# A change to a kernel

A Trainium2 kernel in raw Bass. Each change is traced through the code before it is run; then its result is given, and at the end why.

## The inputs

From the reference program:

~~~python
D_MODEL = 1024
BATCH = 1
SEQ = 512
DEPTH = 2
DEC_BATCH = 1
DEC_SEQ = 512
PAST_LEN = 128
MLA_HEADS = 8
MLA_NOPE = 64
MLA_ROPE = 32
MLA_V = 64
Q_LORA = 256
KV_LORA = 128
ROPE_THETA = 10000.0
Q_BLOCK = 128
GDN_HEADS = 8
GDN_DK = 64
GDN_DV = 64
CONV_WIDTH = 3
CHUNK = 64
D_FF = -(-8 * D_MODEL // (3 * 256)) * 256
NORM_EPS = 1e-6
MIX_WIDTH = MLA_HEADS * MLA_V + GDN_HEADS * GDN_DV
QKV_CH = GDN_HEADS * (2 * GDN_DK + GDN_DV)
IN_SPLITS = (Q_LORA, KV_LORA, MLA_ROPE, QKV_CH, GDN_HEADS * GDN_DV, 2 * GDN_HEADS, 2 * GDN_HEADS)
IN_COLS = sum(IN_SPLITS)
IN_SPLIT_POINTS = tuple(int(v) for v in np.cumsum(IN_SPLITS)[:-1])
kernel_name = "hymba_mla_gdn_bidir_encoder"
_drawn_inputs = setup_inputs
def setup_inputs(seed: int = 0) -> dict:
    key = jax.random.key(seed)
    ks = jax.random.split(key, 20)
    f32 = jnp.float32
    def w(k, shape, fan_in):
        return jax.random.normal(k, shape, f32) * (fan_in ** -0.5)
    def gain(k, shape):
        return 1.0 + 0.02 * jax.random.normal(k, shape, f32)
    dt = jnp.exp(jax.random.uniform(ks[12], (DEPTH, 2, GDN_HEADS), f32, math.log(1e-3), math.log(1e-1)))
    return {
        "x_prompt": jax.random.normal(ks[0], (BATCH, SEQ, D_MODEL), f32),
        "x_sample": jax.random.normal(ks[1], (DEC_BATCH, DEC_SEQ, D_MODEL), f32),
        "norm_attn": gain(ks[2], (DEPTH, D_MODEL)),
        "w_in": w(ks[3], (DEPTH, D_MODEL, IN_COLS), D_MODEL),
        "q_norm": gain(ks[4], (DEPTH, Q_LORA)),
        "w_q_up": w(ks[5], (DEPTH, Q_LORA, MLA_HEADS * (MLA_NOPE + MLA_ROPE)), Q_LORA),
        "kv_norm": gain(ks[6], (DEPTH, KV_LORA)),
        "w_kv_up": w(ks[7], (DEPTH, KV_LORA, MLA_HEADS * (MLA_NOPE + MLA_V)), KV_LORA),
        "conv_w": w(ks[8], (DEPTH, CONV_WIDTH, QKV_CH), CONV_WIDTH),
        "a_log": jnp.log(jax.random.uniform(ks[9], (DEPTH, 2, GDN_HEADS), f32, 1.0, 16.0)),
        "dt_bias": dt + jnp.log(-jnp.expm1(-dt)),
        "gdn_norm": gain(ks[10], (DEPTH, GDN_DV)),
        "w_out": w(ks[11], (DEPTH, MIX_WIDTH, D_MODEL), MIX_WIDTH),
        "norm_ffn": gain(ks[13], (DEPTH, D_MODEL)),
        "w_gate": w(ks[14], (DEPTH, D_MODEL, D_FF), D_MODEL),
        "w_up": w(ks[15], (DEPTH, D_MODEL, D_FF), D_MODEL),
        "w_down": w(ks[16], (DEPTH, D_FF, D_MODEL), D_FF),
        "norm_final": gain(ks[17], (D_MODEL,)),
    }
def setup_inputs(seed=0):
    import zlib
    import numpy as np
    out = dict(_drawn_inputs(seed))
    spreads = {}
    factors = {'q_norm': 8.0, 'kv_norm': 8.0, 'gdn_norm': 3.859, 'norm_ffn': 2.701, 'norm_final': 2.867}
    for name, (base, spread) in spreads.items():
        noise = np.random.default_rng([zlib.crc32(name.encode()), seed]).standard_normal(out[name].shape)
        drawn = base * np.exp(spread * noise) if base else spread * noise
        out[name] = __import__('jax').numpy.asarray(drawn.astype(out[name].dtype))
    for name, factor in factors.items():
        out[name] = (out[name] * factor).astype(out[name].dtype)
    return out
~~~

## The kernel

This version passes the check below. Parts that the changes do not touch are left out, as marked.

~~~python
from contextlib import ExitStack
import numpy as np
import concourse.bass as bass
from concourse import mybir
F32 = mybir.dt.float32
F32R = mybir.dt.float32r
ALU = mybir.AluOpType
ACT = mybir.ActivationFunctionType
AX_X = mybir.AxisListType.X
P = 128
D = 1024
KD = D // P
S = 512
NSEQ = 2
DEPTH = 2
HEADS = 8
NOPE, ROPE, DV = 64, 32, 64
QK = NOPE + ROPE
Q_LORA, KV_LORA = 256, 128
FF = 2816
NF = FF // P
EPS = 1e-6
ATT_SCALE = float(QK) ** -0.5
CH = 64
NCH = S // CH
PAIRS = HEADS // 2
SW = PAIRS * CH
BD = PAIRS * P
LEVELS = 6
DOWN_K = (8, 7, 7)
W_IN, W_Q, W_KV, W_OUT, W_GU, W_DOWN = 20, 2, 2, KD, 2 * NF, 3 * KD
B_Q = W_IN
B_KV = B_Q + W_Q
B_OUT = B_KV + W_KV
B_GU = B_OUT + W_OUT
B_DOWN = B_GU + W_GU
BLOCKS = B_DOWN + W_DOWN
BW = KD * P
T_Q = W_IN
T_KN = T_Q + HEADS
T_V = T_KN + HEADS
T_OUT = T_V + S // P
T_GU = T_OUT + KD
T_DOWN = T_GU + 2 * NF
TILES = T_DOWN + KD
L_LAT, L_Y, L_FFN, L_A = KD, KD + 3, KD + 7, 2 * KD + 7
SPLITS = L_A + NF
TMPS = L_A
N_FFN, SUMS = 1, 2
Q_FFN, SQUARES = KD, 2 * KD
PT_QLAT, PT_KVLAT, PT_MISC, PT_Q, PT_K, PT_V, PT_Z = 0, 2, 3, 4, 8, 12, 16
LAT_SQ_AT, LAT_SUM_AT = 6, 10
ROW_B = 32
C_NF, C_QN, C_KVN, C_CONV, C_DT, C_ALOG, C_GN = 0, 8, 10, 11, 47, 48, 49
NPAR = 50
def constants():
    t = np.arange(CH)
    cols, at = [], {}
    def add(name, m):
        full = np.zeros((P, m.shape[1]), np.float32)
        full[:m.shape[0]] = m
        at[name] = (sum(c.shape[1] for c in cols), m.shape[1])
        cols.append(full)
    def two(m):
        return np.kron(np.eye(2), m)
# ... lines 66 to 72 left out
    add("upto0", np.tile(le, (2, 1)))
    add("upto1", np.tile(ge, (2, 1)))
    add("eye_pair", np.tile(np.eye(CH), (2, 1)))
# ... lines 76 to 100 left out
def build(nc, xT, w_in, w_q, w_kv, w_out, w_gu, w_down, par, gains, const, out):
    _, at = constants()
    with ExitStack() as ctx:
# ... lines 104 to 106 left out
        def take(name, shape, dt=F32):
            nonlocal pos
            n = int(np.prod(shape[1:]))
            assert pos + n <= total, (name, pos + n, total)
            t = nc.alloc_sbuf_tensor_at(name, shape, dt, offset=base + 4 * pos)
            pos += (n + 7) // 8 * 8
            return t
        X = take("X", [P, NSEQ, KD, S])
# ... lines 115 to 120 left out
        C = take("C", [P, const.shape[1]])
        PAR = take("PAR", [P, NPAR])
        GAIN = take("GAIN", [P, DEPTH + 1, KD])
        NEGA = take("NEGA", [P, 1])
# ... lines 125 to 129 left out
        PRJ = take("PRJ", [P, W_IN, S])
        O = PRJ[:, 0:4, :]
# ... lines 132 to 135 left out
        LAT = take("LAT", [P, 5, S])
        pos = here
        KH = take("KH", [QK, HEADS, S])
        QH = take("QH", [QK, HEADS, S])
        V = take("V", [P, S // P, HEADS * DV])
        VS = take("VS", [P, 2, S // P, DV])
        here, pos = pos, h_at + PAIRS * S
        RT = take("RT", [P, 2, S])
        pos = here
        pos = work
        PEXP = take("PEXP", [P, 2, S])
        PT = take("PT", [P, S // P, S])
        pos = work
        GT = take("GT", [P, NCH, 16])
        G = take("G", [P, S])
# ... lines 151 to 155 left out
        gdn = []
# ... lines 157 to 179 left out
        SG = take("SG", [P, 2, S])
        def c(name, rows=slice(0, P)):
            a, n = at[name]
            return C[rows, a:a + n]
        def pairs(ap):
            return ap.rearrange("p (q t) -> p q t", q=PAIRS)
        def halves(ap):
            return ap.rearrange("p (q h t) -> p q h t", q=PAIRS, h=2)
        def twice(ap):
            return pairs(ap).unsqueeze(2).to_broadcast([P, PAIRS, 2, CH])
        def spread(ap, n, w=CH):
            return ap.unsqueeze(2).to_broadcast([P, n, w])
        def each(ap, n=PAIRS, w=CH):
            return ap.unsqueeze(1).to_broadcast([P, n, w])
        def tile_of(t, i, rows=slice(0, P)):
            return t[rows, bass.ds(i, 1), :].rearrange("p o t -> p (o t)")
        def x_tile(s, k):
            return X[:, bass.ds(s, 1), k, :].rearrange("p o t -> p (o t)")
        bank = [ctx.enter_context(nc.psum_tensor(f"bank{i}", [P, S], F32)) for i in range(8)]
        ss_bank = bank[7]
        def sem(name):
            return ctx.enter_context(nc.semaphore(name))
# ... lines 202 to 212 left out
        krope_parts, krope_ready = sem("krope_parts"), sem("krope_ready")
        qrope_parts, qrope_ready, qnope_ready = sem("qrope_parts"), sem("qrope_ready"), sem("qnope_ready")
        head_staged = sem("head_staged")
# ... lines 216 to 224 left out
        lat_sq, lat_sum, lat_ln, lat_rstd = sem("lat_sq_ready"), sem("lat_sum_ready"), sem("lat_ln"), sem("lat_rstd_ready")
        head_sq, head_sum, head_ln, head_rstd = (
            sem("head_sq_ready"), sem("head_sum_ready"), sem("head_ln"), sem("head_rstd_ready"))
        gated_step, fin_ready = sem("gated_step"), sem("fin_ready")
        idle = {str(x.engine): sem(f"idle_{i}") for i, x in enumerate((nc.tensor, nc.vector, nc.scalar, nc.gpsimd))}
        per_dir = ("staged kv_staged decay_rhs decay_psum beta_psum decay_exp cols_exp dtm db kbe_qg kk_psum "
                   "mt_at nat_psum kv masked b1_psum y_psum y_ready z_psum zt_psum t_ready tt_ready ks_psum r_ready vn_psum "
                   "vn_ready su_psum o_psum scaled state_new o_added").split()
        gs = [{n: sem(f"{n}{d}") for n in per_dir} for d in range(2)]
        B = [bank[0:3] + bank[6:7], bank[3:6] + bank[7:8]]
        def wait_x(e, it, half):
            for b in range(2):
                e.wait_ge(tile_free[b], it * (TILES // 2) + (half * (T_GU // 2) + 1))
        def wait_tile_out(e, it, t):
            e.wait_ge(tile_free[t % 2], it * (TILES // 2) + (t // 2 + 2))
        def alone(e):
            e.sem_inc(idle[str(e.engine)], 1)
        block = ctx.enter_context(nc.Block())
        @block.sync
        def _(e):
# ... lines 245 to 250 left out
            with e.Fori(0, DEPTH) as L, e.Fori(0, NSEQ) as s:
                it = L * NSEQ + s
                def load(b, slot, src, width):
                    e.wait_ge(w_lo, it * BLOCKS + (b + 1))
                    e.dma_start(Wraw[:, slot, 0:width], src).then_inc(w_loaded[slot], 16)
                def load_pair(i, b0, n, w, width):
                    for j in range(2):
                        load(i + (b0 + j), j, w[bass.ds(L * n + i + j, 1), :, :].rearrange("o p n -> p (o n)"), width)
                def loads(b0, n, w, width, first=0):
                    with e.Fori(first, n // 2) as half:
                        load_pair(half * 2, b0, n, w, width)
# ... lines 262 to 285 left out
        def _(e):
            e.wait_ge(const_loaded, 32)
            e.wait_ge(x_loaded[0], 16)
            def square(inp, q0, k):
                e.wait_ge(sq_used, q0 + (k + 1 + (k == 0)))
                alone(e)
                e.activation(sq[:, k % 2, :], inp, ACT.Square).then_inc(sq_ready, 1)
            def root(n0, n, q0, k, width):
                e.wait_ge(sq_used, q0 + (k + 2))
                e.activation(rstd[:, :], ss_bank[:, :], ACT.Ln, scale=1.0 / width, bias=c("eps"))\
                    .then_inc(ln_ready, 1)
                e.wait_ge(ln_ready, n0 + (n + 2))
                e.activation(rstd[:, :], rstd[:, :], ACT.Exp, scale=-0.5).then_inc(rstd_ready, 1)
            def split_attn(m, k):
                e.wait_ge(tmp_ready, m + (k + 1))
                e.activation(H_hi[:, k, :], tmp[:, k % 2, :], ACT.Copy).then_inc(hi_ready, 1)
# ... lines 302 to 307 left out
            with e.Fori(0, DEPTH) as L, e.Fori(0, NSEQ) as s:
                it = e.snap(L * NSEQ + s)
                n0, q0, l0, m0 = it * SUMS, it * SQUARES, it * SPLITS, it * TMPS
                b0, t0 = it * BLOCKS, it * TILES
                def split_w(b, slot, width, used):
                    e.wait_ge(w_loaded[slot], b0 * 8 + ((b - slot) * 8 + 16))
                    if used is not None:
                        e.wait_ge(used[0], used[1])
                    e.activation(Whi[:, slot, 0:width], Wraw[:, slot, 0:width], ACT.Copy).then_inc(w_hi, 1)
                def after_tile(t):
                    return tile_ready, t0 + (t + 1)
                def split_tmp(l, dst):
                    e.wait_ge(tmp_ready, m0 + (l + 1))
                    e.activation(dst, tmp[:, l % 2, :], ACT.Copy).then_inc(hi_ready, 1)
                split_w(0, 0, BW, (down_part, it * (2 * KD) + 1))
                wait_x(e, it, 0)
                split_w(1, 1, BW, None)
                for t in range(W_IN):
# ... lines 326 to 337 left out
                    elif t == LAT_SUM_AT + 1:
# ... lines 339 to 342 left out
                        e.wait_ge(lat_ln, it * 2 + 2)
                        e.activation(LAT[:, 3:5, :], LAT[:, 3:5, :], ACT.Exp, scale=-0.5).then_inc(lat_rstd, 1)
                    elif t == W_IN - 3:
                        for k in range(2):
# ... lines 347 to 349 left out
                for h in range(HEADS):
                    e.wait_ge(tile_ready, t0 + (T_Q + h + 1))
                    e.activation(QH[0:64, h, :], bank[h % 2][0:64, :], ACT.Copy).then_inc(qnope_ready, 1)
                    if h % PAIRS == PAIRS - 1:
                        split_w(B_KV + h // PAIRS, h // PAIRS, S, None)
                e.wait_ge(krope_parts, it * 3 + 3)
                e.activation(KH[64:96, :, :], RT[64:96, 0:1, :].to_broadcast([ROPE, HEADS, S]), ACT.Copy)\
                    .then_inc(krope_ready, 1)
                split_w(B_OUT, 0, BW, after_tile(T_KN + 7))
                for t in range(T_V, T_V + S // P):
                    e.wait_ge(tile_ready, t0 + (t + 1))
                    e.activation(V[:, t - T_V, :], bank[t % 2][:, :], ACT.Copy).then_inc(tile_free[t % 2], 1)
                split_w(B_OUT + 1, 1, BW, after_tile(T_V + 3))
                def outputs_high(hp):
                    e.wait_ge(pv_done[1], it * PAIRS + hp + 2)
                    alone(e)
                    e.activation(tile_of(H_hi, hp), bank[6][:, :], ACT.Copy).then_inc(yhi_ready, 1)
                def attend(hp, first):
                    for odd in range(2):
                        h4 = (it * HEADS + hp * 2 + odd) * 4
                        def evict(j):
                            e.wait_ge(pt_psum, h4 + (j + 1))
                            e.activation(PT[:, :, j * P:(j + 1) * P],
                                         bank[4 + j % 2][:, :].rearrange("p (k q) -> p k q", k=4), ACT.Copy)\
                                .then_inc(pt_ready, 1)
                        for j in range(4):
                            e.wait_ge(bias_ready, h4 + (j + 1))
                            if j >= 2:
                                e.wait_ge(pt_psum, h4 + (j - 1))
                            e.activation(PEXP[:, j % 2, :], bank[2 + j % 2][:, :], ACT.Exp, bias=stat[:, j, 1:2],
                                         scale=ATT_SCALE, accum_out=stat[:, j, 2:3]).then_inc(exp_ready, 1)
                            if j:
                                evict(j - 1)
                            if j == 1 and not odd and not first:
                                outputs_high(hp - 1)
                        evict(3)
                attend(0, True)
                with e.Fori(1, PAIRS) as hp:
                    attend(hp, False)
                outputs_high(PAIRS - 1)
                e.wait_ge(par_loaded, it * 16 + 16)
                e.wait_ge(g_zero, it + 1)
                e.activation(G2[0:16, 0, :], PRJ[0:16, PT_MISC, :], ACT.Abs, bias=PAR[0:16, C_DT:C_DT + 1])\
                    .then_inc(gate_step, 1)
                e.wait_ge(gate_step, it * 5 + 1)
                e.activation(G2[0:16, 0, :], G2[0:16, 0, :], ACT.Exp, scale=-1.0).then_inc(gate_step, 1)
                e.activation(NEGA[0:16, :], PAR[0:16, C_ALOG:C_ALOG + 1], ACT.Exp).then_inc(gate_step, 1)
                e.activation(G[32:48, :], PRJ[32:48, PT_MISC, :], ACT.Sigmoid).then_inc(gate_step, 1)
# ... lines 398 to 400 left out
                def head_norms(done, n, b0, width):
                    for t in range(n):
                        e.wait_ge(head_sum, it * 12 + (done + t + 1))
                        e.activation(RS8[:, t, :], bank[b0 + t][:, :], ACT.Ln, scale=1.0 / width, bias=c("eps"))\
                            .then_inc(head_ln, 1)
                    for t in range(0, n, 2):
                        e.wait_ge(head_ln, it * 12 + (done + t + 2))
                        e.activation(RS8[:, t:t + 2, :], RS8[:, t:t + 2, :], ACT.Exp, scale=-0.5)\
                            .then_inc(head_rstd, 1)
# ... lines 410 to 415 left out
                def chunk_of(d, n):
                    return (NCH - 1) - n if d else n
                def stage_cols(d, n):
                    for to, fr in ((4, 8), (12, 0)):
                        e.activation(gdn[d]["col"][:, to:to + 4],
                                     GT[:, bass.ds(chunk_of(d, n), 1), fr + d * 4:fr + d * 4 + 4]
                                     .rearrange("p o g -> p (o g)"), ACT.Copy).then_inc(gs[d]["staged"], 1)
                def stage_kq(d, n):
                    for i, t in enumerate((PT_K, PT_Q)):
                        e.activation(gdn[d]["kq"][:, :, i, :], PRJ[:, t:t + PAIRS, bass.ds(chunk_of(d, n) * CH, CH)],
                                     ACT.Copy)
                def stage_diagonal(d, n, nm, t):
                    for h in range(2):
                        rows = slice(h * CH, h * CH + CH)
                        cp = e.activation(halves(gdn[d][nm][:, :])[rows, :, h, :],
                                          PRJ[rows, t:t + PAIRS, bass.ds(chunk_of(d, n) * CH, CH)], ACT.Copy)
                    cp.then_inc(gs[d]["kv_staged"], 1)
                def decays(st):
                    for d in range(2):
                        g, q = gdn[d], gs[d]
                        e.wait_ge(q["decay_psum"], st + 1)
                        e.activation(g["dte"][:, :], B[d][3][:, :], ACT.Exp).then_inc(q["decay_exp"], 1)
                        e.wait_ge(q["beta_psum"], st + 1)
                        e.activation(g["col"][:, 0:4], B[d][1][:, SW:SW + 4], ACT.Exp)
                        e.activation(g["col"][:, 8:12], B[d][1][:, SW + 4:SW + 8], ACT.Exp).then_inc(q["cols_exp"], 1)
                def step(n, last):
                    st = e.snap(it * NCH + n)
                    for l in range(1, LEVELS):
                        for d in range(2):
                            g, q = gdn[d], gs[d]
                            e.wait_ge(q["y_psum"], st * 5 + l)
                            e.activation(g["ys"][:, :], B[d][0][:, :], ACT.Copy).then_inc(q["y_ready"], 1)
                        for d in range(0 if last else 2):
                            g, q = gdn[d], gs[d]
                            if l == 1:
                                e.wait_ge(q["kbe_qg"], st * 2 + 2)
                                alone(e)
                                stage_kq(d, n + 1)
                            elif l == 2:
                                stage_diagonal(d, n + 1, "kc", PT_K)
                            elif l == 4:
                                e.wait_ge(q["scaled"], st + 1)
                                alone(e)
                                stage_cols(d, n + 1)
                            elif l == 5:
                                e.wait_ge(q["zt_psum"], st * 5 + 5)
                                alone(e)
                                stage_diagonal(d, n + 1, "vc", PT_V)
                    for d in range(2):
                        g, q = gdn[d], gs[d]
                        e.wait_ge(q["vn_psum"], st + 1)
                        e.activation(g["vn"][:, :], B[d][1][:, :], ACT.Copy).then_inc(q["vn_ready"], 1)
                    if not last:
                        decays(st + 1)
# ... lines 470 to 517 left out
                def down_w(j, r):
                    b = j * 3 + (B_DOWN + r)
                    if r == 0:
                        used = down_part, it * (2 * KD) + (j * 2 + 1)
                    elif r == 1:
                        used = tile_ready, t0 + (j + T_DOWN)
                    else:
                        used = down_part, it * (2 * KD) + (j * 2 + 2)
                    return b, used
# ... lines 527 to 548 left out
        def _(e):
            e.wait_ge(const_loaded, 32)
            def low_attn(l, k):
                e.wait_ge(hi_ready, l + (k + 1))
                e.tensor_tensor(H_lo[:, k, :], tmp[:, k % 2, :], H_hi[:, k, :].bitcast(F32), ALU.subtract)\
                    .then_inc(lo_ready, 1)
            for k in range(KD):
                low_attn(0, k)
            with e.Fori(0, DEPTH) as L, e.Fori(0, NSEQ) as s:
                it = e.snap(L * NSEQ + s)
                l0, b0, t0 = it * SPLITS, it * BLOCKS, it * TILES
                def low_w(b, slot, width):
                    e.wait_ge(w_hi, b0 + (b + 1))
                    e.tensor_tensor(Wlo[:, slot, 0:width], Wraw[:, slot, 0:width],
                                    Whi[:, slot, 0:width].bitcast(F32), ALU.subtract).then_inc(w_lo, 1)
                def low_tmp(l, parity, dst, hi):
                    e.wait_ge(hi_ready, l0 + (l + 1))
                    e.tensor_tensor(dst, tmp[:, parity, :], hi.bitcast(F32), ALU.subtract).then_inc(lo_ready, 1)
# ... lines 567 to 572 left out
                for k in range(3):
                    low_tmp(L_LAT + k, (L_LAT + k) % 2, QN_lo[:, k, :], QN_hi[:, k, :])
                for j in range(2):
                    low_w(W_IN + j, j, BW)
                for b in range(2):
                    low_w(B_KV + b, b, S)
                for b in range(2):
                    low_w(B_OUT + b, b, BW)
                wait_tile_out(e, it, T_V + 2)
                wait_tile_out(e, it, T_V + 3)
                e.wait_ge(qrope_ready, it * HEADS + HEADS)
                e.wait_ge(qnope_ready, it * HEADS + HEADS)
                alone(e)
                with e.Fori(0, PAIRS) as hp:
                    for odd in range(2):
                        e.wait_ge(pv_done[odd], it * PAIRS + hp + 1)
                        alone(e)
                        e.tensor_copy(RT[0:QK, odd, :], tile_of(QH, hp * 2 + odd, slice(0, QK))).then_inc(head_staged, 1)
                        e.tensor_copy(VS[:, odd, :, :], V[:, :, bass.ds((hp * 2 + odd) * DV, DV)])\
                            .then_inc(head_staged, 1)
                e.wait_ge(ylo_ready, it * PAIRS + PAIRS + 1)
                alone(e)
                e.memset(G[0:48, :], 0.0).then_inc(g_zero, 1)
                e.wait_ge(gate_step, it * 5 + 5)
                e.wait_ge(decay_step, it * 3 + 3)
                alone(e)
                e.memset(O, 0.0).then_inc(o_zero, 1)
                for d in range(2):
                    for n in ("kc", "vc", "st"):
                        ms = e.memset(gdn[d][n][:, :], 0.0)
                    ms.then_inc(gs[d]["state_new"], 1)
                def decay_rhs(st):
                    for d in range(2):
                        g, q = gdn[d], gs[d]
                        e.wait_ge(q["staged"], st * 2 + 2)
                        e.tensor_tensor(pairs(g["rr"][:, 0:SW]), spread(g["col"][:, 12:16], PAIRS),
                                        each(c(f"upto{d}")), ALU.mult).then_inc(q["decay_rhs"], 1)
                        e.tensor_tensor(pairs(g["rr"][:, SW:]), spread(g["col"][:, 4:8], PAIRS),
                                        each(c("eye_pair")), ALU.mult).then_inc(q["decay_rhs"], 1)
                def step(n, last):
                    st = e.snap(it * NCH + n)
                    for l in range(LEVELS):
                        for d in range(2):
                            g, q = gdn[d], gs[d]
                            if l == 0:
                                e.wait_ge(q["mt_at"], st * 2 + 1)
                            elif l == 2:
                                e.wait_ge(q["tt_ready"], st * 6 + 1)
                            elif l > 2:
                                e.wait_ge(q["y_psum"], st * 5 + (l - 2))
                            join = c(f"join{d}{l}").rearrange("p (h t) -> p h t", h=2).unsqueeze(1)
                            e.tensor_tensor(halves(g["ml"][:, l % 2, :]), twice(g["mt"]),
                                            join.to_broadcast([P, PAIRS, 2, CH]), ALU.mult).then_inc(q["masked"], 1)
                    for d in range(2):
                        g, q = gdn[d], gs[d]
                        e.wait_ge(q["cols_exp"], st + 1)
                        e.wait_ge(q["state_new"], st + it + 1)
                        e.wait_ge(q["kbe_qg"], st * 2 + 2)
                        e.wait_ge(q["masked"], st * 6 + 6)
                        e.tensor_tensor(pairs(g["ssc"][:, :]), pairs(g["st"][:, :]),
                                        spread(g["col"][:, 8:12], PAIRS, P), ALU.mult).then_inc(q["scaled"], 1)
                    if not last:
                        decay_rhs(st + 1)
# ... lines 636 to 647 left out
                def gate_up(f, last):
                    for j in range(2):
                        for m in range(2):
                            if last and j:
                                low_w(B_DOWN + m, m, DOWN_K[m] * P)
                            else:
                                low_w((f + j) * 2 + (B_GU + 2 + m), m, BW)
                        a = (lambda t: t[:, f + j, :]) if last else (lambda t: tile_of(t, f + j))
                        low_tmp(f + (L_A + j), (L_A + j) % 2, a(A_lo), a(A_hi))
# ... lines 657 to 667 left out
        def _(e):
            e.wait_ge(const_loaded, 32)
            e.wait_ge(x_loaded[0], 16)
            def normalise_attn(inp, gain, n, l, k):
                e.wait_ge(rstd_ready, n + 1)
                e.wait_ge(lo_ready, l + (k + 1 + (k == 0)))
                alone(e)
                e.scalar_tensor_tensor(tmp[:, k % 2, :], inp, gain, rstd[:, :], ALU.mult, ALU.mult)\
                    .then_inc(tmp_ready, 1)
            for k in range(KD):
                normalise_attn(X[:, 0, k, :], GAIN[:, 0, k:k + 1], 0, 0, k)
            with e.Fori(0, DEPTH) as L, e.Fori(0, NSEQ) as s:
                it = e.snap(L * NSEQ + s)
                n0, l0, t0 = it * SUMS, it * SPLITS, it * TILES
                def tmp_free(l):
                    e.wait_ge(lo_ready, l0 + (l + 1 + (isinstance(l, int) and l == 0)))
                def normalise(inp, gain, n, l, scale=None):
                    if scale is None:
                        scale = rstd[:, :]
                        e.wait_ge(rstd_ready, n0 + (n + 1))
                    tmp_free(l)
                    e.scalar_tensor_tensor(tmp[:, l % 2, :], inp, gain, scale, ALU.mult, ALU.mult)\
                        .then_inc(tmp_ready, 1)
# ... lines 691 to 734 left out
                def outputs_low(hp):
                    e.wait_ge(yhi_ready, it * PAIRS + hp + 1)
                    e.tensor_tensor(tile_of(H_lo, hp), bank[6][:, :], tile_of(H_hi, hp).bitcast(F32), ALU.subtract)\
                        .then_inc(ylo_ready, 1)
                def maximum(h4, j):
                    e.wait_ge(sc_ready, h4 + (j + 1))
                    j = j % 4
                    e.tensor_reduce(stat[:, j, 0:1], bank[2 + j % 2][:, :], AX_X, ALU.max).then_inc(max_ready, 1)
                def bias(h4, j):
                    e.wait_ge(max_ready, h4 + (j + 1))
                    j = j % 4
                    e.tensor_scalar(stat[:, j, 1:2], stat[:, j, 0:1], -ATT_SCALE, None, ALU.mult)\
                        .then_inc(bias_ready, 1)
                def attend(hp, first, last):
                    for odd in range(2):
                        h4 = (it * HEADS + hp * 2 + odd) * 4
                        if first and not odd:
                            for j in range(2):
                                maximum(h4, j)
                                bias(h4, j)
                        for j in range(4):
                            e.wait_ge(exp_ready, h4 + (j + 1))
                            e.reciprocal(stat[:, j, 3:4], stat[:, j, 2:3]).then_inc(rsum_ready, 1)
                            e.wait_ge(rsum_ready, h4 + (j + 1))
                            e.tensor_scalar(PEXP[:, j % 2, :], PEXP[:, j % 2, :], stat[:, j, 3:4], None, ALU.mult)\
                                .then_inc(prob_ready, 1)
                            if j < 2 or not (last and odd):
                                maximum(h4, j + 2)
                                bias(h4, j + 2)
                            if j == 1 and not odd and not first:
                                outputs_low(hp - 1)
# ... lines 766 to 790 left out
                def decays(st):
                    for d in range(2):
                        g, q = gdn[d], gs[d]
                        e.wait_ge(q["decay_exp"], st + 1)
                        e.tensor_tensor(pairs(g["dtm"]), pairs(g["dte"][:, 0:SW]), each(c(f"upto{d}")), ALU.mult)\
                            .then_inc(q["dtm"], 1)
                    for d in range(2):
                        g, q = gdn[d], gs[d]
                        e.wait_ge(q["cols_exp"], st + 1)
                        e.wait_ge(q["dtm"], st + 1)
                        e.tensor_tensor(g["db"], g["dtm"], B[d][1][:, 0:SW], ALU.mult).then_inc(q["db"], 1)
                def step(n, last):
# ... lines 803 to 808 left out
                    for d in range(2):
# ... lines 810 to 812 left out
                        e.tensor_tensor(pairs(g["mt"]), halves(B[d][3][:, :])[:, :, 0, :], pairs(g["db"]), ALU.mult)\
                            .then_inc(q["mt_at"], 1)
                    for d in range(2):
                        g, q = gdn[d], gs[d]
                        e.tensor_tensor(pairs(g["at"][:, :]), halves(B[d][3][:, :])[:, :, 1, :], pairs(g["dtm"]), ALU.mult)\
                            .then_inc(q["mt_at"], 1)
                    for d in range(2):
                        g, q = gdn[d], gs[d]
                        e.wait_ge(q["nat_psum"], st + 1)
                        e.wait_ge(q["cols_exp"], st + 1)
                        for i, (nm, b) in enumerate((("kg", 0), ("bv", 1))):
                            e.tensor_tensor(pairs(g[nm][:, :]), pairs(B[d][b][:, :]),
                                            spread(g["col"][:, 4 * i:4 * i + 4], PAIRS, P), ALU.mult)\
                                .then_inc(q["kv"], 1)
                        e.wait_ge(q["b1_psum"], st + 1)
                        eye = each(c("eye"), PAIRS, P)
                        e.tensor_tensor(pairs(g["T"][:, :]), eye, pairs(B[d][2][:, :]), ALU.subtract)\
                            .then_inc(q["t_ready"], 1)
                        e.tensor_tensor(pairs(g["TT"][:, :]), eye, pairs(g["ml"][:, 0, :]), ALU.subtract)\
                            .then_inc(q["tt_ready"], 1)
                    for d in range(2):
                        g, q = gdn[d], gs[d]
# ... lines 835 to 838 left out
                    for l in range(1, LEVELS):
                        for d in range(2):
                            g, q = gdn[d], gs[d]
                            if l < LEVELS - 1:
                                e.wait_ge(q["z_psum"], st * 4 + l)
                                e.wait_ge(q["t_ready"], st * 5 + l)
                                e.tensor_tensor(g["T"][:, :], g["T"][:, :], B[d][1][:, :], ALU.subtract)\
                                    .then_inc(q["t_ready"], 1)
                            e.wait_ge(q["zt_psum"], st * 5 + l)
                            e.wait_ge(q["tt_ready"], st * 6 + l)
                            e.tensor_tensor(g["TT"][:, :], g["TT"][:, :], B[d][2][:, :], ALU.subtract)\
                                .then_inc(q["tt_ready"], 1)
                    for d in range(2):
                        g, q = gdn[d], gs[d]
                        e.wait_ge(q["ks_psum"], st + 1)
                        e.wait_ge(q["kv"], st * 2 + 2)
                        e.tensor_tensor(g["r"][:, :], g["bv"][:, :], B[d][0][:, :], ALU.subtract)\
                            .then_inc(q["r_ready"], 1)
                    if not last:
                        decays(st + 1)
                    for d in range(2):
                        g, q = gdn[d], gs[d]
                        e.wait_ge(q["o_psum"], st + 1)
                        e.wait_ge(q["scaled"], st + 1)
                        e.tensor_tensor(g["st"][:, :], g["ssc"][:, :], B[d][2][:, :], ALU.add)\
# ... lines 864 to 866 left out
                        oc = O[:, :, bass.ds(chunk[d] * CH, CH)]
                        e.tensor_tensor(oc, oc, pairs(B[d][0][:, 0:SW]), ALU.add).then_inc(q["o_added"], 1)
                decays(it * NCH)
                e.wait_ge(o_zero, it + 1)
# ... lines 871 to 890 left out
                def residual(t, b, k):
                    e.wait_ge(tile_ready, t0 + t + 1)
                    xt = X[:, bass.ds(s, 1), bass.ds(k, 1), :].rearrange("p o k t -> p (o k t)")
                    e.tensor_tensor(xt, xt, bank[b][:, :], ALU.add).then_inc(tile_free[b], 1)
# ... lines 895 to 928 left out
        def _(e):
            e.wait_ge(const_loaded, 32)
            def sum_squares(ones, n_idx, q_idx, k, slot, first, last):
                e.wait_ge(sq_ready, q_idx + (k + 1))
                if first:
                    e.wait_ge(ln_ready, n_idx + 1)
                e.matmul(ss_bank[:, :], ones, sq[:, slot, :], start=first, stop=last).then_inc(sq_used, 1)
            for k in range(KD):
                sum_squares(c("ones"), 0, 0, k, k % 2, k == 0, k == KD - 1)
            with e.Fori(0, DEPTH) as L, e.Fori(0, NSEQ) as s:
# ... lines 939 to 941 left out
                def bank_free(t, b):
                    e.wait_ge(tile_free[b], it * (TILES // 2) + ((t - b) // 2 + 1))
                def weights(b):
                    e.wait_ge(w_lo, b0 + (b + 3))
                def three(out_, w, a, first, last):
                    e.matmul(out_, w[0], a[0], start=first, stop=False)
                    e.matmul(out_, w[0], a[1], start=False, stop=False)
                    return e.matmul(out_, w[1], a[0], start=False, stop=last)
                def w_part(slot, a, n):
                    return Whi[:, slot, a:a + n], Wlo[:, slot, a:a + n]
                def dense(slot, b, k0=KD, split=None):
                    for k in range(KD):
                        if k >= k0:
                            e.wait_ge(lo_ready, l0 + (split + k + 3))
                        mm = three(bank[b][:, :], w_part(slot, k * P, P), (H_hi[:, k, :], H_lo[:, k, :]),
                                   k == 0, k == KD - 1)
                    return mm
                def dense_pair(i, b, t, k0=KD, split=None):
                    for j in range(2):
                        weights(i * 2 + (b + j))
                        e.wait_ge(tile_free[j], it * (TILES // 2) + (i + (t // 2 + 1)))
                        dense(j, j, KD if j else k0, split).then_inc(tile_ready, 1)
# ... lines 964 to 975 left out
                for h in range(HEADS):
# ... lines 977 to 980 left out
                    if h >= 2:
                        e.wait_ge(qnope_ready, it * HEADS + (h - 1))
                        alone(e)
                    for k in range(2):
# ... lines 985 to 988 left out
                for h in range(HEADS):
                    t = T_KN + h
                    bank_free(t, t % 2)
                    if h < 2:
                        e.wait_ge(qnope_ready, it * HEADS + (HEADS - 1 + h))
                        alone(e)
                    three(bank[t % 2][0:64, :], w_part(0, h * NOPE, NOPE), (QN_hi[:, 2, :], QN_lo[:, 2, :]),
                          True, True).then_inc(tile_ready, 1)
                weights(B_KV + 1)
                for k in range(S // P):
# ... lines 999 to 1001 left out
                    lat = [q[:, 2, k * P:(k + 1) * P] for q in (QN_hi, QN_lo)]
                    three(bank[t % 2][:, :], lat, wv, True, True).then_inc(tile_ready, 1)
                wait_tile_out(e, it, T_KN + 6)
                wait_tile_out(e, it, T_KN + 7)
                e.wait_ge(krope_ready, it + 1)
                alone(e)
                def scores(hp, odd, j, first=False):
                    h = it * HEADS + hp * 2 + odd
                    if j == 0:
                        e.wait_ge(head_staged, h * 2 + 2)
                    if not first:
                        e.wait_ge(exp_ready, h * 4 + (j - 1))
                    e.matmul(bank[2 + j % 2][:, :], RT[0:QK, odd, j * P:(j + 1) * P],
                             tile_of(KH, hp * 2 + odd, slice(0, QK)), start=True, stop=True).then_inc(sc_ready, 1)
                def attend(hp, last):
                    for odd in range(2):
                        h4 = (it * HEADS + hp * 2 + odd) * 4
                        for j in range(4):
                            if j < 2:
                                scores(hp, odd, j + 2)
                            elif j == 2 and not (last and odd):
                                scores(hp + odd, 1 - odd, 0)
                            e.wait_ge(prob_ready, h4 + (j + 1))
                            if j >= 2:
                                e.wait_ge(pt_ready, h4 + (j - 1))
                            for k in range(4):
                                mm = e.transpose(bank[4 + j % 2][:, k * P:(k + 1) * P],
                                                 PEXP[:, j % 2, k * P:(k + 1) * P], c("eye"))
                            mm.then_inc(pt_psum, 1)
                            if j == 3 and not (last and odd):
                                scores(hp + odd, 1 - odd, 1)
                        e.wait_ge(pt_ready, h4 + 4)
                        if not odd:
                            e.wait_ge(ylo_ready, it * PAIRS + hp + 1)
                            alone(e)
                        for k in range(4):
                            mm = e.matmul(bank[6][64 * odd:64 * odd + 64, :], VS[:, odd, k, :], PT[:, k, :],
                                          start=(k == 0), stop=(k == 3))
                        mm.then_inc(pv_done[odd], 1)
                for j in range(2):
                    scores(0, 0, j, first=True)
# ... lines 1043 to 1045 left out
                def head_sums(done, n, b0):
                    for t in range(n):
                        e.wait_ge(head_sq, it * 12 + (done + t + 1))
                        alone(e)
                        e.matmul(bank[b0 + t][:, :], c("ones_pair"), SQ8[:, t, :], start=True, stop=True)\
                            .then_inc(head_sum, 1)
                wait_tile_out(e, it, T_V + 2)
                wait_tile_out(e, it, T_V + 3)
                head_sums(0, 8, 0)
                e.wait_ge(head_ln, it * 12 + 8)
# ... lines 1056 to 1063 left out
                def heads(dst, lhs, rhs):
                    for p in range(PAIRS):
                        w = slice(p * P, (p + 1) * P)
                        mm = e.matmul(dst[:, w], lhs[:, w], rhs[:, w], start=True, stop=True)
                    return mm
                def turned(dst, src):
                    for p in range(PAIRS):
                        w = slice(p * P, (p + 1) * P)
                        mm = e.transpose(dst[:, w], src[:, w], c("eye"))
                    return mm
                def decays(st):
                    for d in range(2):
                        g, q = gdn[d], gs[d]
                        e.wait_ge(q["decay_rhs"], st * 2 + 2)
                        alone(e)
                        e.matmul(B[d][3][:, 0:SW], c(f"after{d}"), g["rr"][:, 0:SW], start=True, stop=True)
                        e.matmul(B[d][3][:, SW:], c("ones_pair"), g["rr"][:, 0:SW], start=True, stop=True)\
                            .then_inc(q["decay_psum"], 1)
                def betas(d):
                    g, q = gdn[d], gs[d]
                    e.matmul(B[d][1][:, SW:SW + 4], c(f"after{d}"), g["col"][:, 12:16], start=True, stop=True)
                    e.matmul(B[d][1][:, SW + 4:SW + 8], c("ones_pair"), g["col"][:, 12:16], start=True, stop=True)
                    e.matmul(B[d][1][:, 0:SW], c("ones_pair"), g["rr"][:, SW:], start=True, stop=True)\
                        .then_inc(q["beta_psum"], 1)
                def step(n, last):
# ... lines 1089 to 1096 left out
                    for d in range(2):
# ... lines 1098 to 1103 left out
                        turned(B[d][0], g["kc"])
                        turned(B[d][1], g["vc"]).then_inc(q["nat_psum"], 1)
                    for d in range(2):
                        g, q = gdn[d], gs[d]
                        e.wait_ge(q["masked"], st * 6 + 1)
                        alone(e)
                        turned(B[d][2], g["ml"][:, 0, :]).then_inc(q["b1_psum"], 1)
                    for l in range(1, LEVELS):
                        for d in range(2):
                            g, q = gdn[d], gs[d]
                            e.wait_ge(q["t_ready"], st * 5 + l)
                            e.wait_ge(q["masked"], st * 6 + (l + 1))
                            if l == 1:
                                e.wait_ge(q["kv"], st * 2 + 2)
                            alone(e)
                            heads(B[d][0][:, :], g["ml"][:, l % 2, :], g["T"]).then_inc(q["y_psum"], 1)
                        for d in range(2):
                            g, q = gdn[d], gs[d]
                            e.wait_ge(q["y_ready"], st * 5 + l)
                            e.wait_ge(q["tt_ready"], st * 6 + l)
                            alone(e)
                            if l < LEVELS - 1:
                                heads(B[d][1][:, :], g["TT"], g["ys"]).then_inc(q["z_psum"], 1)
                            heads(B[d][2][:, :], g["ys"], g["TT"]).then_inc(q["zt_psum"], 1)
                    for d in range(2):
                        g, q = gdn[d], gs[d]
                        e.wait_ge(q["state_new"], st + it + 1)
                        e.wait_ge(q["kbe_qg"], st * 2 + 2)
                        alone(e)
                        heads(B[d][0][:, :], g["kbe"], g["st"]).then_inc(q["ks_psum"], 1)
                    for d in range(2):
                        g, q = gdn[d], gs[d]
                        e.wait_ge(q["r_ready"], st + 1)
                        e.wait_ge(q["tt_ready"], st * 6 + 6)
                        alone(e)
                        heads(B[d][1][:, :], g["TT"], g["r"]).then_inc(q["vn_psum"], 1)
                    if not last:
                        for d in range(2):
                            e.wait_ge(gs[d]["mt_at"], st * 2 + 2)
                        decays(st + 1)
                    for d in range(2):
# ... lines 1145 to 1165 left out
                dense_pair(1, B_OUT, T_OUT)
                def ffn_sums(i, first=False, last=False):
                    for j in range(2):
                        sum_squares(c("ones"), n0 + N_FFN, q0, i * 2 + (Q_FFN + j), j, first and j == 0, last and j == 1)
# ... lines 1170 to 1177 left out
                def down_pair(i):
                    for j in range(2):
                        e.wait_ge(tile_free[j], it * (TILES // 2) + (i + (T_DOWN // 2 + 1)))
                        k0 = 0
                        for r, nk in enumerate(DOWN_K):
                            weights(i * 6 + (B_DOWN + 3 * j + r))
                            e.wait_ge(lo_ready, l0 + (L_A + k0 + nk + 2))
                            for k in range(nk):
                                mm = three(bank[j][:, :], w_part((3 * j + r) % 2, k * P, P),
                                           (A_hi[:, k0 + k, :], A_lo[:, k0 + k, :]), k0 + k == 0, k0 + k == NF - 1)
                            mm.then_inc(tile_ready if r == 2 else down_part, 1)
                            k0 += nk
# ... lines 1190 to 1197 left out
def blocks(w, tiles):
    depth, k, n = w.shape
    w = w.reshape(depth, k // P, P, tiles, n // tiles)
    return np.ascontiguousarray(w.transpose(0, 3, 2, 1, 4).reshape(depth * tiles, P, -1))
def kernel(**inputs):
# ... lines 1203 to 1236 left out
    args = [nc.dram_tensor(k, v.shape, mybir.dt.from_np(v.dtype), kind="ExternalInput").ap() for k, v in arrays.items()]
    args.append(nc.dram_tensor("out", (NSEQ, KD, P, S), F32, kind="ExternalOutput").ap())
# ... lines 1239 to 1243 left out
~~~

## The check

Each version is built for the chip and then run in the instruction-level simulator with its race detector on. The run must end, and the outputs must be finite and agree with the reference within bounds. A version can fail by a data race, a semaphore race, a deadlock, NaN or inf, wrong values, a read of memory that it has not written, or a refusal by the build. The simulator fills memory that was never written with NaN and refuses most reads of bytes that still belong to an earlier tile. The race detector takes semaphore waits and drains, with what follows from them, as order. Queue order serves between TensorE's matmuls and transposes, except in the row-tile case below; on another engine it does not order a compute instruction's write after an earlier compute instruction's read, whatever the distance. It also counts as data races, when nothing orders them, two engines on one PSUM bank and 32-partition quadrant, reads included; two matmuls from different row tiles of one tiling mode into one bank and quadrant; and two Pool instructions in which different Q7 cores both read or both write the same 16 partitions, the cores being counted from each operand's start partition. A wait on an engine's compute instruction covers its earlier compute instructions. Most reads of SBUF or PSUM bytes last written under another tensor's name are refused, padding included.

## Change 1, to the kernel above

~~~diff
--- before.py
+++ after.py
@@ -228,7 +228,7 @@
         gated_step, fin_ready = sem("gated_step"), sem("fin_ready")
         idle = {str(x.engine): sem(f"idle_{i}") for i, x in enumerate((nc.tensor, nc.vector, nc.scalar, nc.gpsimd))}
         per_dir = ("staged kv_staged decay_rhs decay_psum beta_psum decay_exp cols_exp dtm db kbe_qg kk_psum "
-                   "mt_at nat_psum kv masked b1_psum y_psum y_ready z_psum zt_psum t_ready tt_ready ks_psum r_ready vn_psum "
+                   "mt_at nat_psum kg_ready bv_ready masked b1_psum y_psum y_ready z_psum zt_psum t_ready tt_ready ks_psum r_ready vn_psum "
                    "vn_ready su_psum o_psum scaled state_new o_added").split()
         gs = [{n: sem(f"{n}{d}") for n in per_dir} for d in range(2)]
         B = [bank[0:3] + bank[6:7], bank[3:6] + bank[7:8]]
@@ -355,11 +355,9 @@
                 e.wait_ge(krope_parts, it * 3 + 3)
                 e.activation(KH[64:96, :, :], RT[64:96, 0:1, :].to_broadcast([ROPE, HEADS, S]), ACT.Copy)\
                     .then_inc(krope_ready, 1)
-                split_w(B_OUT, 0, BW, after_tile(T_KN + 7))
                 for t in range(T_V, T_V + S // P):
                     e.wait_ge(tile_ready, t0 + (t + 1))
                     e.activation(V[:, t - T_V, :], bank[t % 2][:, :], ACT.Copy).then_inc(tile_free[t % 2], 1)
-                split_w(B_OUT + 1, 1, BW, after_tile(T_V + 3))
                 def outputs_high(hp):
                     e.wait_ge(pv_done[1], it * PAIRS + hp + 2)
                     alone(e)
@@ -387,6 +385,8 @@
                 with e.Fori(1, PAIRS) as hp:
                     attend(hp, False)
                 outputs_high(PAIRS - 1)
+                for b in range(2):
+                    split_w(B_OUT + b, b, BW, None)
                 e.wait_ge(par_loaded, it * 16 + 16)
                 e.wait_ge(g_zero, it + 1)
                 e.activation(G2[0:16, 0, :], PRJ[0:16, PT_MISC, :], ACT.Abs, bias=PAR[0:16, C_DT:C_DT + 1])\
@@ -440,6 +440,14 @@
                         e.activation(g["col"][:, 8:12], B[d][1][:, SW + 4:SW + 8], ACT.Exp).then_inc(q["cols_exp"], 1)
                 def step(n, last):
                     st = e.snap(it * NCH + n)
+                    for d in range(2):
+                        g, q = gdn[d], gs[d]
+                        e.wait_ge(q["nat_psum"], st + 1)
+                        alone(e)
+                        for p in range(PAIRS):
+                            w = slice(p * P, (p + 1) * P)
+                            cp = e.activation(g["bv"][:, w], B[d][1][:, w], ACT.Copy, scale=g["col"][:, 4 + p:5 + p])
+                        cp.then_inc(q["bv_ready"], 1)
                     for l in range(1, LEVELS):
                         for d in range(2):
                             g, q = gdn[d], gs[d]
@@ -576,23 +584,29 @@
                     low_w(W_IN + j, j, BW)
                 for b in range(2):
                     low_w(B_KV + b, b, S)
-                for b in range(2):
-                    low_w(B_OUT + b, b, BW)
-                wait_tile_out(e, it, T_V + 2)
-                wait_tile_out(e, it, T_V + 3)
                 e.wait_ge(qrope_ready, it * HEADS + HEADS)
                 e.wait_ge(qnope_ready, it * HEADS + HEADS)
+                e.wait_ge(krope_ready, it + 1)
                 alone(e)
-                with e.Fori(0, PAIRS) as hp:
+                def stage_pair(hp, first):
                     for odd in range(2):
                         e.wait_ge(pv_done[odd], it * PAIRS + hp + 1)
                         alone(e)
                         e.tensor_copy(RT[0:QK, odd, :], tile_of(QH, hp * 2 + odd, slice(0, QK))).then_inc(head_staged, 1)
+                        if first and not odd:
+                            wait_tile_out(e, it, T_V + 2)
+                            wait_tile_out(e, it, T_V + 3)
+                            alone(e)
                         e.tensor_copy(VS[:, odd, :, :], V[:, :, bass.ds((hp * 2 + odd) * DV, DV)])\
                             .then_inc(head_staged, 1)
+                stage_pair(0, True)
+                with e.Fori(1, PAIRS) as hp:
+                    stage_pair(hp, False)
                 e.wait_ge(ylo_ready, it * PAIRS + PAIRS + 1)
                 alone(e)
                 e.memset(G[0:48, :], 0.0).then_inc(g_zero, 1)
+                for b in range(2):
+                    low_w(B_OUT + b, b, BW)
                 e.wait_ge(gate_step, it * 5 + 5)
                 e.wait_ge(decay_step, it * 3 + 3)
                 alone(e)
@@ -820,10 +834,8 @@
                         g, q = gdn[d], gs[d]
                         e.wait_ge(q["nat_psum"], st + 1)
                         e.wait_ge(q["cols_exp"], st + 1)
-                        for i, (nm, b) in enumerate((("kg", 0), ("bv", 1))):
-                            e.tensor_tensor(pairs(g[nm][:, :]), pairs(B[d][b][:, :]),
-                                            spread(g["col"][:, 4 * i:4 * i + 4], PAIRS, P), ALU.mult)\
-                                .then_inc(q["kv"], 1)
+                        e.tensor_tensor(pairs(g["kg"][:, :]), pairs(B[d][0][:, :]),
+                                        spread(g["col"][:, 0:4], PAIRS, P), ALU.mult).then_inc(q["kg_ready"], 1)
                         e.wait_ge(q["b1_psum"], st + 1)
                         eye = each(c("eye"), PAIRS, P)
                         e.tensor_tensor(pairs(g["T"][:, :]), eye, pairs(B[d][2][:, :]), ALU.subtract)\
@@ -851,7 +863,7 @@
                     for d in range(2):
                         g, q = gdn[d], gs[d]
                         e.wait_ge(q["ks_psum"], st + 1)
-                        e.wait_ge(q["kv"], st * 2 + 2)
+                        e.wait_ge(q["bv_ready"], st + 1)
                         e.tensor_tensor(g["r"][:, :], g["bv"][:, :], B[d][0][:, :], ALU.subtract)\
                             .then_inc(q["r_ready"], 1)
                     if not last:
@@ -1008,7 +1020,7 @@
                 def scores(hp, odd, j, first=False):
                     h = it * HEADS + hp * 2 + odd
                     if j == 0:
-                        e.wait_ge(head_staged, h * 2 + 2)
+                        e.wait_ge(head_staged, h * 2 + 1)
                     if not first:
                         e.wait_ge(exp_ready, h * 4 + (j - 1))
                     e.matmul(bank[2 + j % 2][:, :], RT[0:QK, odd, j * P:(j + 1) * P],
@@ -1031,6 +1043,7 @@
                             if j == 3 and not (last and odd):
                                 scores(hp + odd, 1 - odd, 1)
                         e.wait_ge(pt_ready, h4 + 4)
+                        e.wait_ge(head_staged, (it * HEADS + hp * 2 + odd) * 2 + 2)
                         if not odd:
                             e.wait_ge(ylo_ready, it * PAIRS + hp + 1)
                             alone(e)
@@ -1114,13 +1127,15 @@
                             e.wait_ge(q["t_ready"], st * 5 + l)
                             e.wait_ge(q["masked"], st * 6 + (l + 1))
                             if l == 1:
-                                e.wait_ge(q["kv"], st * 2 + 2)
+                                e.wait_ge(q["kg_ready"], st + 1)
                             alone(e)
                             heads(B[d][0][:, :], g["ml"][:, l % 2, :], g["T"]).then_inc(q["y_psum"], 1)
                         for d in range(2):
                             g, q = gdn[d], gs[d]
                             e.wait_ge(q["y_ready"], st * 5 + l)
                             e.wait_ge(q["tt_ready"], st * 6 + l)
+                            if l == 1:
+                                e.wait_ge(q["bv_ready"], st + 1)
                             alone(e)
                             if l < LEVELS - 1:
                                 heads(B[d][1][:, :], g["TT"], g["ys"]).then_inc(q["z_psum"], 1)
~~~

### Trace

1. Hunks in order.
 - `per_dir`: `kv` becomes `kg_ready` and `bv_ready`.
 - Scalar: `split_w(B_OUT, 0)` and `split_w(B_OUT + 1, 1)` leave the V copies and follow `outputs_high(PAIRS - 1)`, with `used=None`.
 - Scalar `step`: four Copy activations per direction build `bv` from `B[d][1]` (banks 1 and 4), scaled by `col[:, 4+p:5+p]`.
 - Pool: `low_w(B_OUT + b)` moves after the `G` memset; a `krope_ready` wait is added; head 0's `RT` copy precedes the V waits; `hp = 0` is peeled.
 - Vector: keeps only `kg`; `r` waits `bv_ready`.
 - Tensor: scores wait `head_staged` at 2h+1, PV at 2h+2; `y` at l=1 waits `kg_ready`, z/zt at l=1 wait `bv_ready`.

2. Semaphores and legality. Both old printed waits on `kv` are replaced; no other printed line uses it, and the unseen lines cannot be read here. `per_dir` grows from 31 to 32 names, so two more semaphores in all. The new activation takes a PSUM input, an SBUF output and a `[128,1]` scale. The Trainium skill's ScalarE page gives `func(scale * in + bias)` with per-partition pointer operands and lets ScalarE read PSUM, so the form is legal. Pair p covers columns p*128 to p*128+127, matching the old `spread(col[:, 4:8], PAIRS, P)`.

3. Is `col[:, 4:8]` written before the scale reads it? `stage_cols` writes it on Scalar with `staged`. Pool's `decay_rhs` waits `staged >= st*2+2`, Tensor's `decays` waits `decay_rhs >= st*2+2`, and the step's transposes follow on Tensor. Scalar waits `nat_psum >= st+1`. For st=0 this is 1, for st=7 it is 8, one increment per step. The semaphore chain covers the write, and does not lean on Scalar's own queue.

4. Can the next `stage_cols` overwrite `col[:, 4:8]` while `bv` reads it? It runs at l=4 after `scaled >= st+1`. Pool's `scaled` requires `masked >= st*6+6`; `masked` at l=5 waits `y_psum >= st*5+3`. Tensor issues that y after its l=1 `bv_ready` wait. The read is therefore complete, and `kg`'s read of columns 0:4 is ordered through `kg_ready` before the `vn_psum` that precedes the next `decays`.

5. Banks. `bv` reads `B[d][1]`, last written by the `turned(...vc)` that increments `nat_psum`. The next printed write there is z at l=1, which now waits `bv_ready >= st+1`. Could Vector share the bank meanwhile? Its `kg` reads `B[d][0]`, then `B[d][2]`; its next read of `B[d][1]` is after `z_psum`. The earlier `db` read was issued before `mt`; how Tensor is held before its transposes is in lines 1098 to 1103, unaltered. y at l=1 overwrites `B[d][0]` only after `kg_ready`. No collision appears.

6. Lifetime of `bv`. Step n+1's write follows `nat_psum >= st+2`; Tensor earlier passed `r_ready >= st+1` for step n, so Vector's read of the old `bv` is finished. `cp.then_inc` sits on the fourth copy, and a wait on it covers the other three. `r` then reads a complete `bv` under the same name. The layout lines 157 to 179 are unseen, so aliasing among gdn tiles cannot be settled further.

7. Does the Scalar wait at the head of `step` form a cycle? It needs Tensor's transposes of the same step, which need staging and decays issued by Scalar before this step. The printed lines between those and `nat_psum` need nothing from Scalar later in the step. Tensor's l=1 z needs `bv_ready`, which Scalar issues before `y_ready`. Both directions are filled before either `y_ready`, so the order is consistent.

8. W_OUT move, counters. Order of blocks in `w_hi` and `w_lo` is unchanged. `load(b)` asks `w_lo >= b+1` and `weights(b)` asks `b+3`, consistent with a starting value of 2: block b-2 done gives b+1, block b done gives b+3. Loads of B_OUT need only the KV blocks. Later loads need B_OUT's `low_w`. Could the PAR load be trapped behind them? Scalar does both splits before `par_loaded`; Pool does its `low_w` before `gate_step`. `g_zero` precedes the Pool waits on `w_hi`, and Scalar's splits precede its `g_zero` wait. No cycle.

9. W_OUT move, overwrites. With `used=None`, are Whi slots 0 and 1 still being read? Tensor's last readers are T_KN and T_V matmuls. `outputs_high(3)` waits `pv_done[1] >= it*4+5`, and those PV matmuls follow all T_V matmuls on Tensor, where matmuls complete in program order by the Trainium skill's TensorE page. Wlo is covered through `w_hi`.

10. Waits that went from Pool's staging. The old `low_w(B_OUT)` waits placed Pool after Scalar's KH copy that reads `RT[64:96, 0:1]`. The new `krope_ready >= it+1` restores that for the write of `RT[0:QK, 0, :]`. QH is complete by `qrope_ready` and `qnope_ready`. VS for head 0 still waits T_V+2 and T_V+3, whose `tile_free` comes from Scalar's V copies, two per bank, so V is whole. Might `RT` slot 0 overlie the latents that T_V still reads? RT rows 64:96 already hold the rotary key while the latents are live, so the two cannot share bytes; slot 1 is written after the V waits.

11. `head_staged`. Each head adds RT then VS: 1, 2 for head 0; 3, 4 for head 1; 15, 16 for head 7. Scores at h*2+1 therefore see RT; PV at h*2+2 sees VS, placed before the matmuls for each odd. Both increments come from Pool in order. Does early scoring touch a busy bank? Tensor keeps the T_KN+6/7 and `krope_ready` waits, and Pool's `qrope_ready` wait precedes head 0's increment. PEXP is written by Scalar, whose V copies first waited for T_V+3. Reuse: Pool's RT write for (hp, odd) waits `pv_done[odd] >= it*4+hp+1`, after the prior pair's scores and PV. In trip hp=1, odd=1 that is 2, given by hp=0; scores for that head come at odd=0, j=2, later than that PV. No deadlock.

12. Weighing. Every removed wait examined has a replacement or a transitive chain. The riskiest new access is Scalar's read of bank `B[d][1]` against Tensor's z write; the `bv_ready` wait at l=1 closes it. Unseen gdn layout and possible unseen `kv` uses leave residual doubt. The forecast is a pass.

Verdict before the run: it passes the check (chance of passing: 83 in 100).

### Result

The version passed the check.

## Why change 1 passed

A near version failed with a data race:

~~~text
RaceCondition: Single-core race (core 0)
WRITE(RT_71) without proper synchronization with prior op READ(RT_71) which is Activation instruction #77, but this WRITE is only synchronized with Activation instructions through #76.
Prior Instruction I-772 : ACT Activation wait:S[krope_parts]>=R[Activation_tmp_769] out=[dt.float32@KH_67_set+262144:[[4096, 32], [1, 4096]]] in=[dt.float32@RT_71_set+65536:[[1024, 32], [0, 8], [1, 512]], 0, 1, 0] func=ActivationFunctionType.Copy  update:S[krope_ready]++1
Current Instruction I-1969 :  PL TensorCopy out=[dt.float32@RT_71_set:[[1024, 96], [1, 512]]] in=[dt.float32@QH_68_set:[[4096, 96], [1, 512]]]  update:S[head_staged]++1
~~~

From that version to this one:

~~~diff
--- before.py
+++ after.py
@@ -587,4 +587,5 @@
                 e.wait_ge(qrope_ready, it * HEADS + HEADS)
                 e.wait_ge(qnope_ready, it * HEADS + HEADS)
+                e.wait_ge(krope_ready, it + 1)
                 alone(e)
                 def stage_pair(hp, first):
~~~

The easiest place to break was Pool's first `RT` copy. Scalar builds the rotary key rows with `e.activation(KH[64:96, :, :], RT[64:96, 0:1, :].to_broadcast([ROPE, HEADS, S]), ACT.Copy)`, and Pool then writes `RT[0:QK, 0, :]`, whose rows 64 to 95 are those same bytes.

Before the change, Pool reached that copy only after `low_w(B_OUT + b, b, BW)`, which waits `w_hi` from Scalar splits issued after the KH copy, and after the `T_V` waits, met by Scalar's V copies. The change moves the first away and puts the second behind the `RT` copy. The remaining `qrope_ready` and `qnope_ready` waits do not reach the KH copy.

The added `e.wait_ge(krope_ready, it + 1)` does: the KH copy itself increments that semaphore, once per iteration.

The near version lacks only that line. Its message names I-772, the KH copy reading `RT_71`, and I-1969, Pool's TensorCopy writing 96 rows of it, and says the write is synchronized only through Activation instruction #76 while the read is #77. The deciding rule is in the message: a cross-engine write needs synchronization that covers the earlier read, here through a wait.

The trace in hindsight. The forecast was right. Step 10 decided it: it names the lost `w_hi` ordering, the `RT[64:96, 0:1]` read and the `krope_ready` wait that restores it. It leaves unsaid that the `T_V` waits, now behind the `RT` copy, had also ordered that read.

The numbers tested hold: `per_dir` 31 to 32 names; `bv_ready` and `nat_psum` one per step; `head_staged` 1, 2 for head 0 and 15, 16 for head 7; `pv_done[1] >= it*4+5` in `outputs_high(3)`.

Steps 2, 5 and 6 rest partly on left-out lines: other uses of `kv`, lines 1098 to 1103 and the gdn layout; step 8 infers the load order and the starting `w_lo` value. The pass settles those doubts for the simulator; behaviour on a chip is not run.

To carry over. When waits are moved later or removed in front of a cross-engine write, list every earlier read of those bytes that they ordered, and check that a remaining or new wait reaches each such read itself, not just an earlier instruction of that engine.
